# A change to a kernel

A Trainium2 kernel in raw Bass. Each change is traced through the code before it is run; then its result is given, and at the end why.

## The inputs

From the reference program:

~~~python
D_MODEL = 1024
BATCH = 1
SEQ = 128
DEPTH = 2
DEC_BATCH = 1
DEC_SEQ = 256
PAST_LEN = 128
GRID_W = 64
N_HEADS = 8
N_KV_HEADS = 2
HEAD_DIM = 64
GQA_GROUP = N_HEADS // N_KV_HEADS
AXIS_ROPE_DIM = HEAD_DIM // 2
ROPE_THETA = 10000.0
Q_BLOCK = 128
ATT_Q = N_HEADS * HEAD_DIM
ATT_KV = N_KV_HEADS * HEAD_DIM
CONV_CH = 512
CONV_K = 31
FOURIER_GROUPS = 4
FOURIER_GROUP_CH = 128
FOURIER_CH = FOURIER_GROUPS * FOURIER_GROUP_CH
SGU_GROUPS = 4
SGU_GROUP_CH = 128
SGU_CH = SGU_GROUPS * SGU_GROUP_CH
CHUNK = 128
FFN_DIM = 2816
N_SUBLAYERS = 3
N_MOD = 3 * N_SUBLAYERS
EVEN_IN = ATT_Q + 2 * ATT_KV + 2 * CONV_CH
EVEN_OUT = ATT_Q + CONV_CH
ODD_IN = FOURIER_CH + 2 * SGU_CH
ODD_OUT = FOURIER_CH + SGU_CH
N_EVEN = (DEPTH + 1) // 2
N_ODD = DEPTH // 2
RMS_EPS = 1e-6
LN_EPS = 1e-5
kernel_name = 'hybrid_diffusion_prefix_trunk_step'
_drawn_inputs = setup_inputs
def setup_inputs(seed: int = 0) -> dict:
    key = jax.random.key(seed)
    ks = jax.random.split(key, 25)
    def nrm(k, shape, s):
        return jax.random.normal(k, shape, jnp.float32) * s
    return {
        'x_prompt': nrm(ks[0], (BATCH, SEQ, D_MODEL), 1.0),
        'x_sample': nrm(ks[1], (DEC_BATCH, DEC_SEQ, D_MODEL), 1.0),
        'cache_k': nrm(ks[2], (DEC_BATCH, N_EVEN, PAST_LEN, N_KV_HEADS, HEAD_DIM), 1.0),
        'cache_v': nrm(ks[3], (DEC_BATCH, N_EVEN, PAST_LEN, N_KV_HEADS, HEAD_DIM), 1.0),
        'c': nrm(ks[4], (DEC_BATCH, D_MODEL), 1.0),
        'c_ctx': nrm(ks[5], (D_MODEL,), 1.0),
        'w_mod': nrm(ks[6], (DEPTH, D_MODEL, N_MOD * D_MODEL), 0.3 * D_MODEL ** -0.5),
        'b_mod': nrm(ks[7], (DEPTH, N_MOD * D_MODEL), 0.01),
        'norm_g': 1.0 + nrm(ks[8], (DEPTH, N_SUBLAYERS, D_MODEL), 0.05),
        'ffn_w_in': nrm(ks[9], (DEPTH, 2, D_MODEL, 2 * FFN_DIM), D_MODEL ** -0.5),
        'ffn_w_out': nrm(ks[10], (DEPTH, 2, FFN_DIM, D_MODEL), FFN_DIM ** -0.5),
        'ev_w_in': nrm(ks[11], (N_EVEN, D_MODEL, EVEN_IN), D_MODEL ** -0.5),
        'ev_w_out': nrm(ks[12], (N_EVEN, EVEN_OUT, D_MODEL), EVEN_OUT ** -0.5),
        'q_norm_g': 1.0 + nrm(ks[13], (N_EVEN, HEAD_DIM), 0.05),
        'k_norm_g': 1.0 + nrm(ks[14], (N_EVEN, HEAD_DIM), 0.05),
        'conv_w': nrm(ks[15], (N_EVEN, CONV_K, CONV_CH), CONV_K ** -0.5),
        'conv_b': nrm(ks[16], (N_EVEN, CONV_CH), 0.01),
        'conv_norm_g': 1.0 + nrm(ks[17], (N_EVEN, CONV_CH), 0.05),
        'conv_norm_b': nrm(ks[18], (N_EVEN, CONV_CH), 0.01),
        'od_w_in': nrm(ks[19], (N_ODD, D_MODEL, ODD_IN), D_MODEL ** -0.5),
        'od_w_out': nrm(ks[20], (N_ODD, ODD_OUT, D_MODEL), ODD_OUT ** -0.5),
        'sgu_norm_g': 1.0 + nrm(ks[21], (N_ODD, SGU_CH), 0.05),
        'sgu_norm_b': nrm(ks[22], (N_ODD, SGU_CH), 0.01),
        'sgu_w': nrm(ks[23], (N_ODD, SGU_GROUPS, CHUNK, CHUNK), CHUNK ** -0.5),
        'sgu_b': 1.0 + nrm(ks[24], (N_ODD, SGU_GROUPS, CHUNK), 0.01),
    }
def setup_inputs(seed=0):
    import zlib
    import numpy as np
    out = dict(_drawn_inputs(seed))
    spreads = {}
    factors = {'cache_k': 8.0,
     'cache_v': 8.0,
     'b_mod': 3.836,
     'q_norm_g': 8.0,
     'conv_b': 8.0,
     'conv_norm_g': 8.0,
     'conv_norm_b': 8.0,
     'sgu_norm_g': 8.0,
     'sgu_norm_b': 8.0,
     'sgu_b': 8.0}
    for name, (base, spread) in spreads.items():
        noise = np.random.default_rng([zlib.crc32(name.encode()), seed]).standard_normal(out[name].shape)
        drawn = base * np.exp(spread * noise) if base else spread * noise
        out[name] = __import__('jax').numpy.asarray(drawn.astype(out[name].dtype))
    for name, factor in factors.items():
        out[name] = (out[name] * factor).astype(out[name].dtype)
    return out
~~~

## The kernel

This version passes the check below. Parts that the changes do not touch are left out, as marked.

~~~python
from contextlib import ExitStack
import numpy as np
import concourse.bass as bass
import concourse.mybir as mybir
FP32 = mybir.dt.float32
F32R = mybir.dt.float32r
ALU = mybir.AluOpType
ACT = mybir.ActivationFunctionType
AX = mybir.AxisListType
P = 128
D_MODEL, CTX, LAT, PAST = 1024, 128, 256, 128
TOK = CTX + LAT
TT = TOK // P
# ... lines 14 to 17 left out
HEADS, KV_HEADS, HD = 8, 2, 64
QT = HEADS * HD // P
GRID_W, THETA = 64, 10000.0
CONV_CH, CONV_K = 512, 31
CT = CONV_CH // P
PADW = CONV_K // 2
PAD_AT = [PADW, 2 * PADW + CTX]
PAD_N = 3 * PADW + TOK
CONV_N = PAD_N - (CONV_K - 1)
CONV_AT = [0, CTX + PADW]
N_MOD = 9
# ... lines 29 to 37 stand in the diff
STEP_TILES = [1, 2, 1, 2]
UNIT = 2048
HALF = UNIT // 2
# ... lines 41 to 63 left out
B_BMOD, B_CONV_B = 0, MODT
B_CN_G, B_CN_B, B_SN_G, B_SN_B = (B_CONV_B + CT * i for i in range(1, 5))
# ... lines 66 to 68 left out
F_CH, F_LAT, F_CTX, F_N = 0, 2 * P, 2 * P + 4 * LAT, 2 * P + 4 * LAT + 2 * P
def shape_constants():
    ident = np.eye(P, dtype=np.float32)
# ... lines 72 to 87 left out
    return (ident, np.ascontiguousarray(rope, dtype=np.float32), np.ascontiguousarray(fourier, dtype=np.float32))
# ... lines 89 to 98 left out
        layer, which = FFN_OF[s]
# ... lines 100 to 118 left out
def modulation_pairs(w_mod):
    w = w_mod[0, :, 0:2 * D_MODEL].reshape(KT, P, 2, KT, P).transpose(3, 1, 0, 2, 4)
    return np.ascontiguousarray(w, dtype=np.float32).reshape(KT, P, UNIT)
def columns(*vectors):
    return np.ascontiguousarray(np.concatenate([np.asarray(v, np.float32).reshape(-1, P) for v in vectors]).T)
def modulation_rows(w_mod):
# ... lines 125 to 131 stand in the diff
            return stack.enter_context(nc.sbuf_tensor(name, shape, dt))
        def sem(name):
            return ctx.enter_context(nc.semaphore(name))
        r = ExitStack()
        w_raw = sb("w_raw", [P, RING, UNIT], stack=r)
# ... lines 137 to 139 left out
        m_raw = sb("m_raw", [P, MRING, UNIT])
# ... lines 141 to 143 left out
        ident = sb("ident", [P, P])
        ones = sb("ones", [P, P])
        ones_mean = sb("ones_mean", [P, P])
        eps = sb("eps", [P, 1])
# ... lines 148 to 156 stand in the diff
        m_shift = sb("m_shift", [P, N_SUB, KT, 2])
        m_scale = sb("m_scale", [P, N_SUB, KT, 2])
# ... lines 159 to 172 left out
        p_raw = sb("p_raw", [P, KT - MRING, UNIT], stack=r)
# ... lines 174 to 176 left out
        xt_hi = sb("xt_hi", [P, KT, TOK + 2], F32R, r)
        xt_lo = sb("xt_lo", [P, KT, TOK + 2], F32R, r)
# ... lines 179 to 186 stand in the diff
        qk_sq = sb("qk_sq", [P, QT + 1, TOK], stack=r)
        v_raw = sb("v_raw", [P, TOK], stack=r)
        rope = sb("rope", [P, R_N], stack=r)
        pick_half = sb("pick_half", [P, 2], stack=r)
        rot = sb("rot", [P, QT + 1, LAT], stack=r)
        kdup = sb("kdup", [P, KV_HEADS, TOK + PAST], stack=r)
# ... lines 193 to 203 left out
        srec = sb("srec", [P, HEADS * TT], stack=r)
# ... lines 205 to 218 left out
        ps = ctx.enter_context(nc.psum_tensor("ps", [P, 8, 512], FP32))
# ... lines 220 to 234 left out
        vec_a_in, vectors_in = sem("vec_a_in"), sem("vectors_in")
        setup = sem("setup")
        pick_ready = sem("pick_ready")
# ... lines 238 to 244 left out
        dve_self = sem("dve_self")
# ... lines 246 to 250 left out
        e_in, e_zero, sig_done, glu_done, conv_done = (
            sem(n) for n in ("e_in", "e_zero", "sig_done", "glu_done", "conv_done"))
# ... lines 253 to 256 left out
            sem(n) for n in ("swap_done", "k_roped", "roped", "e_t", "e_tc", "kdup_done", "cache_out"))
        score_done, max_done, exp_done, rec_done, prob_done, pt_done, pt_copied, pv_done = (
# ... lines 259 to 265 stand in the diff
        ln_out = sem("ln_out")
        conv_summed, v_copied, rows_ready = sem("conv_summed"), sem("v_copied"), sem("rows_ready")
# ... lines 268 to 272 left out
        def slot(u):
            return u % RING
# ... lines 275 to 287 stand in the diff
        def _(sp):
            def load_unit(u, i=0):
                sp.wait_ge(unit_done, u + 1 + RING * i)
                sp.dma_start(w_raw[:, slot(u), :].unsqueeze(1),
                             w_units[bass.ds(u + i * RING, 1)].rearrange("u p n -> p u n")).then_inc(raw_in[slot(u)], 16)
            def load_pair(k):
                sp.dma_start(first_pair(k), w_pairs[k]).then_inc(pair_in[k], 16)
            def load_tile(n, i=0):
                sp.wait_ge(tile_used, n + 1 + sum(STEP_TILES) * i)
# ... lines 297 to 299 left out
            def load_ffn(s):
                u0, n = UNIT0[s], TILE0[s]
                if s == 0:
# ... lines 303 to 305 left out
                    load_pair(2)
                    load_unit(u0 + 1)
# ... lines 308 to 314 stand in the diff
                        sp.dma_start(cond_row(cnd), src.to_broadcast([P, D_MODEL])).then_inc(rows_in, 16)
                else:
# ... lines 317 to 337 left out
            sp.dma_start(cond_raw[:], cond_cols).then_inc(cond_in, 16)
            sp.dma_start(ident[:], k_ident).then_inc(const_in, 16)
            sp.dma_start(vec_a[:], cols_a).then_inc(vec_a_in, 16)
            for h in range(2):
                half = slice(h * KT // 2, (h + 1) * KT // 2)
                sp.dma_start(x[:, half, :], x_cols[:, half, :]).then_inc(x_in[h], 16)
# ... lines 344 to 347 left out
            sp.wait_ge(a_ready, 2 * KT)
            sp.wait_ge(unit_done, RING + UNIT0[1])
            for dst, src in ((rope[:], k_rope), (ck_nat[:], cache_k[0, 0].rearrange("t g d -> t (g d)")),
                             (v_nat[:, TT, :], cache_v[0, 0].rearrange("t g d -> t (g d)"))):
# ... lines 352 to 357 stand in the diff
            for j in range(M1_UNITS):
                load_unit(u + j)
                if j == 4:
                    sp.wait_ge(a_ready, 5 * KT)
                    sp.wait_ge(unit_done, RING + u + 2)
                    sp.dma_start(ws_nat[:], sgu_w[0].rearrange("g p q -> p g q")).then_inc(o_in, 16)
                    for h in range(2):
                        sp.dma_start(o_g[:, h, :], sgu_rows[h:h + 1, :].to_broadcast([P, CONV_CH])).then_inc(rows_ready, 16)
                if j == 5:
                    sp.dma_start(fourier[:], k_fourier).then_inc(o_in, 16)
                    for g in range(CT):
                        sp.dma_start(bs[:, g, :], sgu_b[0, g:g + 1, :].to_broadcast([P, P])).then_inc(o_in, 16)
            load_ffn(5)
            for d in range(KT):
                sp.wait_ge(x_ready, KT * N_SUB + d + 1)
                sp.dma_start(y_cols[:, d, :], x[:, d, :]).then_inc(out_done, 16)
            sp.wait_ge(out_done, 16 * KT)
            sp.wait_ge(cache_out, 32)
        @block.gpsimd
        def _(pool):
            nc.gpsimd.memset(cond[:], 0.0).then_inc(setup, 1)
            nc.gpsimd.memset(ones[:], 1.0).then_inc(setup, 1)
            nc.gpsimd.memset(ones_mean[:], 1.0 / CONV_CH).then_inc(setup, 1)
            nc.gpsimd.memset(eps[:], RMS_EPS).then_inc(setup, 1)
            def add_squares(n):
                for d in range(1, ADDED if n == 1 else KT):
# ... lines 384 to 387 left out
                    nc.gpsimd.tensor_tensor(n_acc[:], first, n_sq[:, d, :], ALU.add).then_inc(acc_done, 1)
# ... lines 389 to 391 left out
            nc.gpsimd.memset(padded[:], 0.0).then_inc(e_zero, 1)
            nc.gpsimd.memset(pick_half[:], 0.0).then_inc(e_zero, 1)
            pool.wait_ge(e_zero, 2)
# ... lines 395 to 400 stand in the diff
                    if m or j > 1:
                        pool.wait_ge(ln_added, (CT - 1) * m + j - 1)
                    nc.gpsimd.tensor_tensor(sq[:, 0, :], sq[:, 0, :], sq[:, j, :], ALU.add).then_inc(ln_added, 1)
# ... lines 404 to 410 left out
        def _(act):
# ... lines 412 to 417 left out
            def split(u, i=0):
                act.wait_ge(raw_in[slot(u)], 16 * (u // RING + 1) + 16 * i)
                act.wait_ge(unit_done, u + 1 + RING * i)
                nc.scalar.activation(w_hi[:, slot(u), :], w_raw[:, slot(u), :], ACT.Copy).then_inc(hi_done, 1)
            def preload(n, func):
                nc.scalar.activation(warm[:, n:n + 1], ones[:, 0:1], func)
            def norm_stats(n):
# ... lines 425 to 436 left out
                nc.scalar.activation(stat[:, 4:4 + TT], ps[:, 0, 0:TT], ACT.Sqrt, scale=1.0 / D_MODEL,
                                     bias=eps[:]).then_inc(root_done, 1)
            def norm(n, d0=0, d1=KT):
                for d in range(d0, d1):
                    for cnd, lo, hi in SEGS:
                        act.wait_ge(full_done, 2 * (KT * n + d) + cnd + 1)
                        nc.scalar.activation(a_hi[:, d, lo:hi], n_full[:, d, lo:hi], ACT.Identity,
                                             bias=m_shift[:, n, d, cnd:cnd + 1]).then_inc(a_hi_done, 1)
            def raw_norm(n, u0):
# ... lines 446 to 448 left out
                def high(d):
                    act.wait_ge(x_ready, KT * n + d + 1)
                    for cnd, lo, hi in SEGS:
                        ins = nc.scalar.activation(xt_hi[:, d, lo:hi], x[:, d, lo:hi], ACT.Copy,
                                                   scale=m_scale[:, n, d, cnd:cnd + 1])
# ... lines 454 to 461 left out
                nc.scalar.activation(stat[:, 4:4 + TT], ps[:, SUM_BANK_RAW, 0:TT], ACT.Sqrt, scale=1.0 / D_MODEL,
                                     bias=eps[:]).then_inc(root_done, 1)
# ... lines 464 to 469 left out
            def ffn(s):
                u0, f = UNIT0[s], FFN_AT[s]
                def raw_step(t):
                    act.wait_ge(raw_scaled, RAW_AT[s] + t + 1)
                    act.wait_ge(h_ready, FT * f + t + 1)
                    for cnd, lo, hi in SEGS:
                        at = V_COLS + 4 * t + cnd
# ... lines 477 to 520 left out
            def sigmoid(n, j):
                act.wait_ge(unit_done, RING + u + n + 1)
# ... lines 523 to 534 stand in the diff
                    m = 2 * (n - 1) + h
                    tile = (QT, None, 0, 1, 2, 3)[m]
                    dst = v_raw[:] if tile is None else qk[:, tile, :]
                    src = ps[:, QKV_BANK[n] + h, 0:TOK]
                    if tile is not None:
                        nc.scalar.activation(qk_sq[:, tile, :], src, ACT.Square).then_inc(qk_sq_done, 1)
                    if tile is None:
                        nc.scalar.activation(dst, src, ACT.Copy).then_inc(qk_copied, 1)
                    else:
                        col = B_KG if tile == QT else B_QG
                        nc.scalar.activation(dst, src, ACT.Copy, scale=vec_b[:, col:col + 1]).then_inc(qk_copied, 1)
            split(u + 2)
            split(u + 3)
# ... lines 548 to 554 stand in the diff
            nc.scalar.activation(v_nat[:, 0:TT, :], ps[:, 7, P:].rearrange("p (a b) -> p a b", a=TT),
                                 ACT.Copy).then_inc(e_tc, 1)
            for g in range(KV_HEADS):
                for o in range(2):
                    nc.scalar.activation(kdup[o * HD:(o + 1) * HD, g, TOK:], ps[g * HD:(g + 1) * HD, 7, 0:PAST],
                                         ACT.Copy, scale=HD ** -0.5).then_inc(kdup_done, 1)
            split(u + 6)
            qkv_evict(3)
            preload(6, ACT.Sqrt)
            act.wait_ge(qk_ms, 1)
# ... lines 565 to 571 stand in the diff
            for g in range(KV_HEADS):
                for o in range(2):
                    nc.scalar.activation(kdup[o * HD:(o + 1) * HD, g, 0:TOK], qk[g * HD:(g + 1) * HD, QT, :],
                                         ACT.Copy, scale=HD ** -0.5).then_inc(kdup_done, 1)
            act.wait_ge(e_t, 2)
            nc.scalar.activation(k_nat[:], ps[:, 3, 0:P], ACT.Copy).then_inc(e_tc, 1)
            act.wait_ge(e_tc, 2)
            act.dma_start(new_cache_k[0, 0].rearrange("t g d -> t (g d)"), k_nat[:]).then_inc(cache_out, 16)
            act.dma_start(new_cache_v[0, 0].rearrange("t g d -> t (g d)"), v_nat[:, 0, :]).then_inc(cache_out, 16)
            sigmoid(6, 3)
            preload(9, ACT.Exp)
            def mix_high(j):
                act.wait_ge(pv_done, TT * (j + 1))
                nc.scalar.activation(a_hi[:, j, :], ps[:, 0, 0:TOK], ACT.Copy).then_inc(mix_hi, 1)
            def width(m):
                return CTX if m % TT == 0 else LAT + PAST
            def flipped_copy(m):
                if m:
                    act.wait_ge(pv_done, m)
                for h in range(2):
                    act.wait_ge(pt_done, 2 * m + h + 1)
                    nc.scalar.activation(prob_t[:, h, 0:width(m)], ps[:, 6 + h, 0:width(m)], ACT.Copy).then_inc(pt_copied, 1)
            for m in range(PAIR_STEPS):
                act.wait_ge(max_done, m + 1)
                if m == 1:
                    act.wait_ge(glu_done, CT)
                if m >= 2:
                    act.wait_ge(pt_done, 2 * (m - 1))
                for h in range(2):
                    n = 2 * m + h
                    ins = nc.scalar.activation(probs(m)[:, h, 0:width(m)], ps[:, SCORE_BANK[m % 2] + h, 0:width(m)], ACT.Exp,
                                               bias=smaxn[:, n:n + 1], scale=stat_row[:, n:n + 1], accum_out=ssum[:, n:n + 1])
                ins.then_inc(exp_done, 1)
                if m >= 4 and (m - 4) % TT == 0:
                    mix_high((m - 4) // TT)
# ... lines 607 to 619 stand in the diff
            mix_high(QT - 1)
            split(u + 9)
            def layer_norm_root(m, src):
                for j in range(CT):
                    act.wait_ge(ln_xc, CT * m + j + 1)
                    nc.scalar.activation(qk_sq[:, j, :] if m == 0 else o_sq[:, j, :], src[:, j, :],
# ... lines 626 to 630 left out
            for j in range(CT):
                act.wait_ge(ln_y, j + 1)
                nc.scalar.activation(qk[:, j, :], qk_sq[:, j, :], ACT.Silu, bias=vec_b[:, B_CN_B + j:B_CN_B + j + 1],
                                     scale=vec_b[:, B_CN_G + j:B_CN_G + j + 1]).then_inc(ln_out, 1)
                act.wait_ge(ln_out, j + 1)
                nc.scalar.activation(a_hi[:, QT + j, :], qk[:, j, :], ACT.Copy).then_inc(mix_hi, 1)
# ... lines 637 to 646 left out
            for j in range(CT):
                act.wait_ge(raw_scaled, RAW_AT[4] + j + 1)
                for cnd, lo, hi in SEGS:
                    at = V_COLS + 2 * j + cnd
# ... lines 651 to 682 left out
            for g in range(CT):
                act.wait_ge(o_four, g + 1)
                for _, lo, hi in SEGS:
                    nc.scalar.activation(a_hi[:, g, lo:hi], ps[:, FOUR_BANK[g], lo:hi], ACT.Copy,
                                         scale=float((hi - lo) * P) ** -0.5).then_inc(mix_hi, 1)
# ... lines 688 to 693 left out
        def _(dve):
            self_n = [0]
            def mark(ins):
                ins.then_inc(dve_self, 1)
                self_n[0] += 1
                return self_n[0]
            def split(u, i=0):
                dve.wait_ge(hi_done, u + 1 + RING * i)
                nc.vector.tensor_tensor(w_lo[:, slot(u), :], w_raw[:, slot(u), :], w_hi[:, slot(u), :].bitcast(FP32),
                                        ALU.subtract).then_inc(lo_done, 1)
# ... lines 704 to 724 left out
            def bias(s, which):
# ... lines 726 to 809 left out
            def ffn(s):
                u0, f, n = UNIT0[s], FFN_AT[s], TILE0[s]
                def raw_steps():
# ... lines 813 to 818 left out
                    for t in range(2):
                        dve.wait_ge(dve_self, ups[t])
                        dve.wait_ge(silu_done, FT * f + t + 1)
                        for cnd, lo, hi in SEGS:
                            at = V_COLS + 4 * t + 2 + cnd
# ... lines 824 to 849 left out
                for rounds, with_tiles in ROUNDS[s]:
                    with dve.Fori(0, rounds) as i:
                        for b in range(RING):
                            at = n + sum(STEP_TILES[:b])
# ... lines 854 to 878 left out
            dve.sem_inc(lo_done, RING)
            dve.sem_inc(tile_used, TRING)
# ... lines 881 to 887 stand in the diff
            dve.wait_ge(x_in[0], 16)
            dve.sem_inc(x_ready, KT // 2)
            for d in range(1, KT):
# ... lines 891 to 896 left out
                nc.vector.tensor_tensor(n_acc[:], n_sq[:, 0, :] if d == 1 else n_acc[:], n_sq[:, d, :],
                                        ALU.add).then_inc(first_sums, 1)
            part_copy(0)
            inverse_rms(0)
            dve.wait_ge(dve_self, biased)
# ... lines 902 to 914 left out
            for k in range(2, KT):
# ... lines 916 to 919 left out
                low(0, k)
# ... lines 921 to 927 stand in the diff
            u = UNIT0[1]
            tap_at = {}
            def taps(j, k0, k1):
                for k in range(k0, k1):
                    if k == 0:
                        ins = nc.vector.tensor_scalar(conv[:, j, :], padded[:, j, 0:CONV_N], conv_wt[:, j, 0:1],
                                                      vec_b[:, B_CONV_B + j:B_CONV_B + j + 1], ALU.mult, ALU.add)
                    else:
                        dve.wait_ge(dve_self, tap_at[j])
                        ins = nc.vector.scalar_tensor_tensor(conv[:, j, :], padded[:, j, k:k + CONV_N],
                                                             conv_wt[:, j, k:k + 1], conv[:, j, :], ALU.mult, ALU.add)
                    if k < CONV_K - 1:
                        tap_at[j] = mark(ins)
                    else:
                        ins.then_inc(conv_done, 1)
            def glu_mul(j):
                dve.wait_ge(sig_done, j + 1)
                dve.wait_ge(e_zero, 1)
                for sgm, lo, hi in SEGS:
                    ins = nc.vector.tensor_tensor(padded[:, j, PAD_AT[sgm]:PAD_AT[sgm] + hi - lo],
                                                  e_sig[:, j % 2, lo:hi], ps[:, GLU_BANK[j], lo:hi], ALU.mult)
                ins.then_inc(glu_done, 1)
# ... lines 950 to 956 stand in the diff
            taps(0, 5, 16)
            split(u + 5)
            taps(0, 16, 24)
            split(u + 6)
            taps(0, 24, 28)
            NS = 2 * TT * (QT + 1)
            dve.wait_ge(qk_stat, 1)
            nc.vector.tensor_scalar(stat[:, 0:NS], ps[:, 6, 0:NS], 1.0 / HD, RMS_EPS, ALU.mult, ALU.add).then_inc(qk_ms, 1)
            taps(0, 28, 30)
            dve.wait_ge(qk_root, 1)
            dve.wait_ge(dve_self, mark(nc.vector.reciprocal(stat_row[:, 0:NS], stat_row[:, 0:NS])))
# ... lines 968 to 972 left out
            dve.wait_ge(glu_done, 2)
# ... lines 974 to 977 left out
            def rotate(at, lo, hi, bank):
                n = hi - lo
                dve.wait_ge(swap_done, at)
                return mark(nc.vector.tensor_tensor(qk[:, lo:hi, CTX:], ps[:, bank, 0:n * LAT].rearrange("p (c b) -> p c b", c=n),
                                                    rope[:, R_SIN:R_SIN + LAT].unsqueeze(1).to_broadcast([P, n, LAT]), ALU.mult))
            def rotated(lo, hi):
                return nc.vector.tensor_tensor(qk[:, lo:hi, CTX:], qk[:, lo:hi, CTX:], rot[:, lo:hi, :], ALU.add)
            dve.wait_ge(e_in, 48)
            dve.wait_ge(qk_copied, QT + 2)
            dve.wait_ge(dve_self, cosines(0, QT))
            for i in range(2):
# ... lines 989 to 1000 stand in the diff
            glu_mul(2)
            def attention(m):
                width = CTX if m % TT == 0 else LAT + PAST
                bank = SCORE_BANK[m % 2]
                dve.wait_ge(score_done, m + 1)
                at = slice(2 * m, 2 * m + 2)
                dve.wait_ge(dve_self, mark(nc.vector.tensor_reduce(smax[:, at], ps[:, bank:bank + 2, 0:width], axis=AX.X,
                                                                   op=ALU.max)))
                nc.vector.scalar_tensor_tensor(smaxn[:, at], smax[:, at], -1.0, stat_row[:, at], ALU.mult,
                                               ALU.mult).then_inc(max_done, 1)
# ... lines 1011 to 1051 stand in the diff
                for j in range(CT):
                    for sgm, lo, hi in SEGS:
                        ins = nc.vector.tensor_tensor(dst[:, j, lo:hi], src[:, j, at[sgm]:at[sgm] + hi - lo],
                                                      ps[:, 4, lo:hi], ALU.subtract)
                    ins.then_inc(ln_xc, 1)
            def layer_norm_scale(m, sums, diag):
                dve.wait_ge(ln_stat, m + 1)
                nc.vector.tensor_scalar(stat[:, 0:TT], sums, 1.0 / CONV_CH, LN_EPS, ALU.mult, ALU.add).then_inc(ln_ms, 1)
                dve.wait_ge(ln_root, m + 1)
                dve.wait_ge(dve_self, mark(nc.vector.reciprocal(stat[:, 8:8 + TT], stat_row[:, 0:TT])))
# ... lines 1062 to 1069 left out
            for j in range(CT):
                nc.vector.tensor_tensor(qk_sq[:, j, :].rearrange("p (a b) -> p a b", a=TT),
                                        qk[:, j, :].rearrange("p (a b) -> p a b", a=TT),
                                        ps[:, 1:1 + TT, TOK:], ALU.mult).then_inc(ln_y, 1)
# ... lines 1074 to 1145 left out
        def _(pe):
            mm = nc.tensor.matmul
# ... lines 1148 to 1194 left out
            def mod_sums(k):
# ... lines 1196 to 1198 left out
                for t in range(KT):
                    j = t % 4
                    ins = mm(ps[32 * j:32 * j + 32, SUM_BANK[k % 2], 0:PAIR], cond[:, t, :],
                             first_pair(k)[:, t * PAIR:(t + 1) * PAIR], start=t < 4, stop=t >= 4)
                ins.then_inc(mod_used, 1)
            def mod_columns(k):
                pe.wait_ge(part_copied, k + 1)
# ... lines 1206 to 1212 stand in the diff
                    ins = mm(out[:, tt:tt + 1], src[:, tt * P:(tt + 1) * P], ones[:, 0:1], start=(k == 0 and tt == 0),
                             stop=last, skip_group_check=True)
                return ins
            def spread(bank, diag):
                for tt in range(TT):
                    ins = mm(ps[:, bank, tt * P:(tt + 1) * P], ones[:], diag[:, tt, :], start=True, stop=True)
# ... lines 1219 to 1281 left out
            def proj_out(u, kt0, d0, last, ready, order=range(4), beside={}):
                pe.wait_ge(lo_done, RING + u + 1)
                for n, d in enumerate(order):
                    for k in range(4):
                        if n == 0:
                            pe.wait_ge(mix_ready, ready + k + 1)
                        at = k * 4 + d
# ... lines 1289 to 1296 left out
            def proj_out_by_row(u, kt0, d0, ready):
                pe.wait_ge(lo_done, RING + u + 1)
                for k in range(4):
                    pe.wait_ge(mix_ready, ready + k + 1)
                    for d in range(4):
                        at = k * 4 + d
# ... lines 1303 to 1376 left out
            pe.wait_ge(glu_done, 1)
# ... lines 1378 to 1386 left out
            pe.wait_ge(glu_done, 2)
            swap(*SWAP_BANKS[2])
            nc.tensor.transpose(ps[:, 3, 0:P], qk[:, QT, 0:CTX], ident[:]).then_inc(e_t, 1)
            pe.wait_ge(qk_ms, 1)
            in_unit(u + 6, GLU_BANK[3])
            pe.wait_ge(glu_done, 3)
# ... lines 1393 to 1407 stand in the diff
                if m >= 2:
                    pe.wait_ge(exp_done, m - 1)
                for h in range(2):
                    o = h * HD
                    ins = mm(ps[:, SCORE_BANK[m % 2] + h, 0:keys.stop - keys.start], qk[o:o + HD, j, tt * P:(tt + 1) * P],
# ... lines 1413 to 1422 stand in the diff
                        ins = nc.tensor.transpose(ps[:, 6 + h, k * P:(k + 1) * P], probs(m)[:, h, k * P:(k + 1) * P], ident[:])
                    ins.then_inc(pt_done, 1)
            def values(m):
# ... lines 1426 to 1430 left out
                for k, v in enumerate(tiles):
                    for h in range(2):
                        ins = mm(ps[h * HD:(h + 1) * HD, 0, tt * P:(tt + 1) * P],
                                 v_nat[:, v, (j // 2) * HD:(j // 2 + 1) * HD], prob_t[:, h, k * P:(k + 1) * P],
                                 start=k == 0, stop=k == len(tiles) - 1)
# ... lines 1436 to 1451 stand in the diff
                ins.then_inc(ln_mean_done, 1)
# ... lines 1453 to 1455 left out
            def means_beside():
                pe.wait_ge(conv_summed, 1)
# ... lines 1458 to 1524 left out
            for g in range(CT):
# ... lines 1526 to 1530 left out
                for cs in range(2):
                    z = slice(g * 2 * P + cs * P, g * 2 * P + (cs + 1) * P)
                    for lt in range(2):
                        at = F_LAT + (2 * lt + cs) * LAT
# ... lines 1535 to 1551 left out
QKV_BANK = {1: 2, 2: 4, 3: 0}
# ... lines 1553 to 1558 left out
V_COLS = 16
BUSY_OPENING = 22
# ... lines 1561 to 1566 stand in the diff
_VECTORS = ["b_mod", "norm_g", "conv_b", "conv_norm_g", "conv_norm_b", "sgu_norm_g", "sgu_norm_b", "q_norm_g", "k_norm_g"]
_PROJECTIONS = ["ffn_w_in", "ffn_w_out", "ev_w_in", "ev_w_out", "od_w_in", "od_w_out"]
_OUTS = [(P, KT, TOK), (1, 1, CTX, KV_HEADS, HD), (1, 1, CTX, KV_HEADS, HD)]
def kernel(**inputs):
# ... lines 1571 to 1578 left out
    tokens = np.concatenate([np.asarray(inputs["x_prompt"])[0], np.asarray(inputs["x_sample"])[0]])
    named["x_cols"] = np.ascontiguousarray(tokens.reshape(TOK, KT, P).transpose(2, 1, 0), dtype=np.float32)
    named["cond_cols"] = columns(inputs["c_ctx"], inputs["c"])
    vectors = {n: np.asarray(inputs[n]) for n in _VECTORS}
    named["cols_a"] = columns(vectors["b_mod"][0], vectors["norm_g"])
    named["cols_b"] = columns(vectors["b_mod"][1], *(vectors[n] for n in _VECTORS[2:7]),
# ... lines 1585 to 1590 stand in the diff
        args.append(nc.dram_tensor(f"in_{name}", a.shape, mybir.dt.from_np(a.dtype), kind="ExternalInput").ap())
    for i, shape in enumerate(_OUTS):
# ... lines 1593 to 1595 left out
    y, new_cache_k, new_cache_v = (result.results[0][f"out_{i}"] for i in range(len(_OUTS)))
    y = np.ascontiguousarray(y.transpose(2, 1, 0)).reshape(1, TOK, D_MODEL)
    return y[:, :CTX], y[:, CTX:], new_cache_k, new_cache_v
~~~

## The check

Each version is built for the chip and then run in the instruction-level simulator with its race detector on. The run must end, and the outputs must be finite and agree with the reference within bounds. A version can fail by a data race, a semaphore race, a deadlock, NaN or inf, wrong values, a read of memory that it has not written, or a refusal by the build. The simulator fills memory that was never written with NaN and refuses most reads of bytes that still belong to an earlier tile.

## Change 1, to the kernel above

~~~diff
--- before.py
+++ after.py
@@ -29,9 +29,12 @@
 N_SUB = 6
 MODT = N_MOD * KT
 RMS_EPS, LN_EPS = 1e-6, 1e-5
-DVE_TILES = CT - 1
-DIAGS = 21
-LAST_DVE_TAPS = 6
+COND_GROUP = 32
+DVE_TILES = 2
+QUADS = 8
+GROUPS = 4
+PAD_W = PAD_N + 1
+QUAD_N = PAD_W - (P // COND_GROUP - 1)
 RING = 4
 MRING = 5
 TRING = 6
@@ -125,7 +128,7 @@
     w = w_mod.transpose(0, 2, 1).reshape(2 * MODT, P, D_MODEL)[FIRST_TILES:]
     return np.ascontiguousarray(w, dtype=np.float32)
 def build(nc, cache_k, cache_v, c, c_ctx, sgu_w, sgu_b, k_ident, k_rope, k_fourier, w_units, w_pairs, w_rows,
-          x_cols, cond_cols, cols_a, cols_b, conv_cols, sgu_rows, y_cols, new_cache_k, new_cache_v):
+          x_cols, cond_cols, cols_a, cols_b, conv_cols, sgu_rows, conv_quads, y_cols, new_cache_k, new_cache_v):
     ctx = ExitStack()
     with ctx:
         def sb(name, shape, dt=FP32, stack=ctx):
@@ -148,9 +151,10 @@
         vec_a = sb("vec_a", [P, A_ROWS])
         vec_b = sb("vec_b", [P, B_ROWS])
         conv_wt = sb("conv_wt", [P, CT, CONV_K])
+        quad_wt = sb("quad_wt", [P, CT - DVE_TILES, GROUPS, QUADS])
         cond = sb("cond", [P, KT, COND_ROWS])
         cond_raw = sb("cond_raw", [P, 2 * KT])
-        mod_pick = sb("mod_pick", [P, 2])
+        mod_pick = sb("mod_pick", [P, COND_GROUP])
         mod_part = sb("mod_part", [P, 2, PAIR])
         scale_bias = sb("scale_bias", [P, KT])
         mod_cols = sb("mod_cols", [P, 2 * MODT, 2])
@@ -179,8 +183,7 @@
         r.close()
         r = ExitStack()
         e_diag = sb("e_diag", [P, TT, P], stack=r)
-        tap_diag = sb("tap_diag", [P, DIAGS, P], stack=r)
-        padded = sb("padded", [P, CT, PAD_N], stack=r)
+        padded = sb("padded", [P, CT, PAD_W], stack=r)
         conv = sb("conv", [P, CT, CONV_N], stack=r)
         e_sig = sb("e_sig", [P, 2, TOK], stack=r)
         qk = sb("qk", [P, QT + 1, TOK], stack=r)
@@ -259,7 +262,9 @@
             sem(n) for n in ("score_done", "max_done", "exp_done", "rec_done", "prob_done", "pt_done", "pt_copied",
                              "pv_done"))
         mix_hi, mix_ready = sem("mix_hi"), sem("mix_ready")
-        diag_ready, tap_used = sem("diag_ready"), sem("tap_used")
+        quad_in = [sem(f"quad_in{i}") for i in range(CT - DVE_TILES)]
+        quad_ready, quad_used, quad_out, half_scaled = (
+            sem(n) for n in ("quad_ready", "quad_used", "quad_out", "half_scaled"))
         ln_mean_done, ln_xc, ln_sq, ln_stat, ln_ms, ln_root, ln_diag, ln_bc, ln_y = (
             sem(n) for n in ("ln_mean_done", "ln_xc", "ln_sq", "ln_stat", "ln_ms", "ln_root",
                              "ln_diag", "ln_bc", "ln_y"))
@@ -275,13 +280,17 @@
         def probs(m):
             return e_sig if m % 2 else prob
         def conv_sum():
-            return rot[:].rearrange("p a b -> p (a b)")[:, 0:CONV_N]
+            return padded[:, 0, 0:CONV_N]
         def mod_rows(b):
             return m_raw[:, b // 2, b % 2 * D_MODEL:(b % 2 + 1) * D_MODEL]
         def cond_row(cnd):
             return mod_rows(TRING + cnd)
         def row_products():
             return mod_rows(TRING + 2)
+        def quad_x(i):
+            return m_raw[:, i, 0:GROUPS * QUAD_N].rearrange("p (g n) -> p g n", g=GROUPS)
+        def quad_w(i):
+            return m_raw[:, 2, i * UNIT // 2:(i + 1) * UNIT // 2].rearrange("p (q c) -> p q c", c=COND_GROUP)
         def first_pair(k):
             return m_raw[:, k, :] if k < MRING else p_raw[:, k - MRING, :]
         @block.sync
@@ -308,7 +317,7 @@
                     for k in range(3, KT):
                         load_pair(k)
                     load_unit(u0 + 2)
-                    for dst, src in ((vec_b[:], cols_b), (conv_wt[:], conv_cols)):
+                    for dst, src in ((vec_b[:], cols_b), (conv_wt[:], conv_cols), (quad_wt[:], conv_quads)):
                         sp.dma_start(dst, src).then_inc(vectors_in, 16)
                     sp.wait_ge(mod_used, MRING)
                     for cnd, src in enumerate((c_ctx.unsqueeze(0), c)):
@@ -352,6 +361,15 @@
                 sp.dma_start(dst, src).then_inc(e_in, 16)
             for n in range(5, M0_UNITS):
                 load_unit(u + n)
+                if n not in QUAD_LOAD:
+                    continue
+                i = QUAD_LOAD.index(n)
+                j = QUAD_TILES[i]
+                sp.wait_ge(glu_done, j + 1)
+                for k in range(P // COND_GROUP):
+                    for g in range(GROUPS):
+                        sp.dma_start(quad_x(i)[k * COND_GROUP:(k + 1) * COND_GROUP, g, :],
+                                     padded[g * COND_GROUP:(g + 1) * COND_GROUP, j, k:k + QUAD_N]).then_inc(quad_in[i], 16)
             load_ffn(2)
             load_ffn(3)
             u = UNIT0[4]
@@ -395,6 +413,14 @@
             nc.gpsimd.memset(pick_half[0:HD, 0:1], 1.0).then_inc(e_zero, 1)
             nc.gpsimd.memset(pick_half[HD:P, 1:2], 1.0).then_inc(e_zero, 1)
             pool.wait_ge(e_zero, 4)
+            pool.wait_ge(vectors_in, 48)
+            pool.wait_ge(pick_ready, 1)
+            for i in range(CT - DVE_TILES):
+                nc.gpsimd.tensor_tensor(quad_w(i),
+                                        mod_pick[:].unsqueeze(1).to_broadcast([P, GROUPS * QUADS, COND_GROUP]),
+                                        quad_wt[:, i].rearrange("p g q -> p (g q)").unsqueeze(2)
+                                        .to_broadcast([P, GROUPS * QUADS, COND_GROUP]), ALU.mult).then_inc(quad_ready, 1)
+            pool.wait_ge(quad_ready, 2)
             def add_channel_squares(m, sq):
                 for j in range(1, CT):
                     pool.wait_ge(ln_sq, CT * m + j + 1)
@@ -523,12 +549,11 @@
                 if j >= 2:
                     act.wait_ge(glu_done, j - 1)
                 nc.scalar.activation(e_sig[:, j % 2, :], ps[:, GLU_BANK[j] + 1, 0:TOK], ACT.Sigmoid).then_inc(sig_done, 1)
-            def tap_diags(k0, k1):
-                for k in range(k0, k1):
-                    if k >= DIAGS + LAST_DVE_TAPS:
-                        act.wait_ge(tap_used, k - DIAGS - LAST_DVE_TAPS + 1)
-                    nc.scalar.activation(tap_diag[:, k % DIAGS, :], ident[:], ACT.Copy,
-                                         scale=conv_wt[:, CT - 1, k:k + 1]).then_inc(diag_ready, 1)
+            def quad_evict(i):
+                j = QUAD_TILES[i]
+                act.wait_ge(quad_used, QUADS * (i + 1))
+                nc.scalar.activation(conv[:, j, :], ps[:, 1, 0:CONV_N], ACT.Identity,
+                                     bias=vec_b[:, B_CONV_B + j:B_CONV_B + j + 1]).then_inc(quad_out, 1)
             def qkv_evict(n):
                 act.wait_ge(unit_done, RING + u + n + 1)
                 for h in range(2):
@@ -548,7 +573,6 @@
             sigmoid(0, 0)
             split(u + 4)
             qkv_evict(1)
-            tap_diags(LAST_DVE_TAPS, LAST_DVE_TAPS + 6)
             split(u + 5)
             qkv_evict(2)
             act.wait_ge(e_t, 1)
@@ -565,7 +589,6 @@
             nc.scalar.activation(stat_row[:, 0:30], stat[:, 0:30], ACT.Sqrt).then_inc(qk_root, 1)
             split(u + 7)
             sigmoid(4, 1)
-            tap_diags(LAST_DVE_TAPS + 6, LAST_DVE_TAPS + DIAGS)
             split(u + 8)
             sigmoid(5, 2)
             act.wait_ge(k_roped, 1)
@@ -607,13 +630,10 @@
                 if m:
                     flipped_copy(m - 1)
                 act.wait_ge(rec_done, m + 1)
-                for h in range(2):
-                    n = 2 * m + h
-                    ins = nc.scalar.activation(probs(m)[:, h, 0:width(m)], probs(m)[:, h, 0:width(m)], ACT.Copy,
-                                               scale=srec[:, n:n + 1])
-                ins.then_inc(prob_done, 1)
-                k = LAST_DVE_TAPS + DIAGS + m
-                tap_diags(k, min(k + 1, CONV_K))
+                nc.scalar.activation(probs(m)[:, 0, 0:width(m)], probs(m)[:, 0, 0:width(m)], ACT.Copy,
+                                     scale=srec[:, 2 * m:2 * m + 1]).then_inc(prob_done, 1)
+                if m in QUAD_OUT:
+                    quad_evict(QUAD_OUT.index(m))
             flipped_copy(PAIR_STEPS - 1)
             preload(7, ACT.Sqrt)
             act.wait_ge(pv_done, PAIR_STEPS)
@@ -881,7 +901,7 @@
             dve.sem_inc(prod_done, RING)
             dve.sem_inc(h_ready, 1)
             dve.wait_ge(const_in, 16)
-            nc.vector.tensor_reduce(mod_pick[:], ident[:].rearrange("p (a b) -> p b a", a=4)[:, 0:2, :], axis=AX.X,
+            nc.vector.tensor_reduce(mod_pick[:], ident[:].rearrange("p (a b) -> p b a", a=4), axis=AX.X,
                                     op=ALU.add).then_inc(pick_ready, 1)
             dve.wait_ge(vec_a_in, 16)
             biased = mark(nc.vector.tensor_scalar(scale_bias[:], vec_a[:, A_BMOD + KT:A_BMOD + 2 * KT], 1.0, None, ALU.add))
@@ -921,7 +941,7 @@
                 if k + 1 < KT:
                     first_modulation(k + 1)
             split(2)
-            dve.wait_ge(vectors_in, 32)
+            dve.wait_ge(vectors_in, 48)
             ffn(0)
             inverse_rms(1)
             norm(1)
@@ -950,7 +970,7 @@
             split(u + 2)
             glu_mul(0)
             split(u + 3)
-            dve.wait_ge(vectors_in, 32)
+            dve.wait_ge(vectors_in, 48)
             dve.wait_ge(glu_done, 1)
             taps(0, 0, 5)
             split(u + 4)
@@ -989,12 +1009,10 @@
                 a = rotate(i + 1, *SWAP_BANKS[i])
             dve.wait_ge(dve_self, a)
             rotated(0, QT).then_inc(roped, 1)
-            taps(1, 0, 2)
             dve.wait_ge(qk_bc, 1)
             nc.vector.tensor_tensor(qk[:, QT, :], qk[:, QT, :], ps[:, BC_BANK_K, 0:TOK], ALU.mult).then_inc(qk_normed, 1)
             dve.wait_ge(qk_normed, 1)
             a = cosines(QT, QT + 1)
-            taps(1, 2, 9)
             dve.wait_ge(dve_self, a)
             dve.wait_ge(dve_self, rotate(3, *SWAP_BANKS[2]))
             rotated(QT, QT + 1).then_inc(k_roped, 1)
@@ -1011,41 +1029,39 @@
             def reciprocals(m):
                 dve.wait_ge(exp_done, m + 1)
                 nc.vector.reciprocal(srec[:, 2 * m:2 * m + 2], ssum[:, 2 * m:2 * m + 2]).then_inc(rec_done, 1)
+            def scale_second(m):
+                width = CTX if m % TT == 0 else LAT + PAST
+                dve.wait_ge(rec_done, m + 1)
+                nc.vector.tensor_scalar(probs(m)[:, 1, 0:width], probs(m)[:, 1, 0:width], srec[:, 2 * m + 1:2 * m + 2], None,
+                                        ALU.mult).then_inc(half_scaled, 1)
             def mix_low(j, src):
                 dve.wait_ge(mix_hi, j + 1)
                 nc.vector.tensor_tensor(a_lo[:, j, :], src, a_hi[:, j, :].bitcast(FP32), ALU.subtract).then_inc(mix_ready, 1)
-            last = CT - 1
-            rest = [1, 2] * (CONV_K - 9) + [2, last] * LAST_DVE_TAPS + [2] * (9 - LAST_DVE_TAPS)
-            at = {1: 9, 2: 0, last: 0}
-            def more_taps(n):
-                for j in rest[:n]:
-                    taps(j, at[j], at[j] + 1)
-                    at[j] += 1
-                del rest[:n]
+            split(u + 8)
             dve.wait_ge(glu_done, 3)
-            split(u + 8)
-            more_taps(6)
+            taps(2, 0, 7)
             glu_mul(3)
             attention(0)
             attention(1)
             dve.wait_ge(glu_done, CT)
             for m in range(PAIR_STEPS):
                 reciprocals(m)
+                scale_second(m)
                 if m >= 4 and (m - 4) % TT == 0:
                     mix_low((m - 4) // TT, ps[:, 0, 0:TOK])
                 if 1 <= m < PAIR_STEPS - 1:
                     attention(m + 1)
-                more_taps(5)
-            assert not rest
-            dve.wait_ge(conv_done, DVE_TILES)
-            dve.wait_ge(dve_self, tap_at[last])
-            a = mark(nc.vector.tensor_tensor(conv_sum(), conv[:, 0, :], conv[:, 1, :], ALU.add))
-            dve.wait_ge(tap_used, CONV_K - LAST_DVE_TAPS)
-            b = mark(nc.vector.tensor_tensor(conv[:, last, :], conv[:, last, :], ps[:, 1, 0:CONV_N], ALU.add))
+                k = 7 + 2 * m + min(m, 3)
+                taps(2, min(k, CONV_K), min(k + 2 + (m < 3), CONV_K))
+                if m == PAIR_STEPS - 2:
+                    dve.wait_ge(conv_done, DVE_TILES)
+                    a = mark(nc.vector.tensor_tensor(conv_sum(), conv[:, 0, :], conv[:, 2, :], ALU.add))
+                    dve.wait_ge(dve_self, a)
+                    dve.wait_ge(quad_out, 1)
+                    a = mark(nc.vector.tensor_tensor(conv_sum(), conv_sum(), conv[:, 1, :], ALU.add))
             dve.wait_ge(dve_self, a)
-            dve.wait_ge(dve_self, mark(nc.vector.tensor_tensor(conv_sum(), conv_sum(), conv[:, 2, :], ALU.add)))
-            dve.wait_ge(dve_self, b)
-            nc.vector.tensor_tensor(conv_sum(), conv_sum(), conv[:, last, :], ALU.add).then_inc(conv_summed, 1)
+            dve.wait_ge(quad_out, 2)
+            nc.vector.tensor_tensor(conv_sum(), conv_sum(), conv[:, 3, :], ALU.add).then_inc(conv_summed, 1)
             mix_low(QT - 1, ps[:, 0, 0:TOK])
             def layer_norm(m, src, dst, sq, at):
                 dve.wait_ge(ln_mean_done, m + 1)
@@ -1206,7 +1222,7 @@
                 if k:
                     pe.wait_ge(first_mods, k)
                 for q in range(PAIR_TILES):
-                    ins = mm(ps[:, 7, 2 * q:2 * q + 2], mod_part[:, k % 2, q * P:(q + 1) * P], mod_pick[:], start=True, stop=True)
+                    ins = mm(ps[:, 7, 2 * q:2 * q + 2], mod_part[:, k % 2, q * P:(q + 1) * P], mod_pick[:, 0:2], start=True, stop=True)
                 ins.then_inc(cols_done, 1)
             def token_sums(out, src, k, last):
                 for tt in range(TT):
@@ -1393,15 +1409,20 @@
             pe.wait_ge(roped, 1)
             pe.wait_ge(kdup_done, 8)
             pe.wait_ge(e_tc, 2)
-            tap = [LAST_DVE_TAPS]
-            def conv_taps(n):
-                for k in range(tap[0], min(tap[0] + n, CONV_K)):
-                    pe.wait_ge(diag_ready, k - LAST_DVE_TAPS + 1)
-                    if k == LAST_DVE_TAPS:
-                        pe.wait_ge(glu_done, CT)
-                    mm(ps[:, 1, 0:CONV_N], tap_diag[:, k % DIAGS, :], padded[:, CT - 1, k:k + CONV_N], start=k == LAST_DVE_TAPS,
-                       stop=k == CONV_K - 1).then_inc(tap_used, 1)
-                    tap[0] = k + 1
+            quad = [0]
+            def conv_quads_of(n):
+                for k in range(quad[0], quad[0] + n):
+                    i, q = k // QUADS, k % QUADS
+                    if q == 0:
+                        pe.wait_ge(quad_in[i], 16 * GROUPS * (P // COND_GROUP))
+                        pe.wait_ge(quad_ready, i + 1)
+                        if i:
+                            pe.wait_ge(quad_out, i)
+                    for g in range(GROUPS):
+                        ins = mm(ps[g * COND_GROUP:(g + 1) * COND_GROUP, 1, 0:CONV_N], quad_w(i)[:, g * QUADS + q, :],
+                                 quad_x(i)[:, g, 4 * q:4 * q + CONV_N], start=q == 0, stop=q == QUADS - 1)
+                    ins.then_inc(quad_used, 1)
+                quad[0] += n
             def scores(m):
                 j, tt = m // TT, m % TT
                 keys = slice(0, CTX) if tt == 0 else slice(CTX, TOK + PAST)
@@ -1413,10 +1434,13 @@
                              kdup[o:o + HD, j // 2, keys], start=True, stop=True)
                 ins.then_inc(score_done, 1)
             def flip(m):
-                pe.wait_ge(prob_done, m + 1)
                 if m == 0:
                     pe.wait_ge(glu_done, CT)
                 for h in range(2):
+                    if h:
+                        pe.wait_ge(half_scaled, m + 1)
+                    else:
+                        pe.wait_ge(prob_done, m + 1)
                     if m:
                         pe.wait_ge(pt_copied, 2 * m + h - 1)
                     for k in range(1 if m % TT == 0 else 3):
@@ -1436,16 +1460,16 @@
                 ins.then_inc(pv_done, 1)
             scores(0)
             scores(1)
-            conv_taps(3)
+            conv_quads_of(QUADS_AT[0])
             for m in range(PAIR_STEPS):
                 if m + 2 < PAIR_STEPS:
                     scores(m + 2)
-                conv_taps(2 if m < PAIR_STEPS - 2 else 1)
+                conv_quads_of(QUADS_AT[1 + m])
                 if m:
                     values(m - 1)
                 flip(m)
             values(PAIR_STEPS - 1)
-            assert tap[0] == CONV_K
+            assert quad[0] == QUADS * (CT - DVE_TILES)
             def means(src, at):
                 for sgm, lo, hi in SEGS:
                     ins = mm(ps[:, 4, lo:hi], ones_mean[:], src[:, at[sgm]:at[sgm] + hi - lo], start=True, stop=True)
@@ -1561,6 +1585,9 @@
 IDLE_BANK, BUSY_SUMS, BUSY_SPREAD = 1, 2, 6
 SCORE_BANK = [4, 2]
 PAIR_STEPS = QT * TT
+QUADS_AT = [4, 1, 1, 1, 1, 0, 2, 1, 1, 1, 1, 1, 1]
+QUAD_OUT = [4, 11]
+QUAD_TILES, QUAD_LOAD = [1, 3], [8, 10]
 SUM_BANK = [6, 4]
 BC_BANK = [(5, 5), (4, 5)]
 _INS = ["cache_k", "cache_v", "c", "c_ctx", "sgu_w", "sgu_b"]
@@ -1585,6 +1612,10 @@
                               *(np.tile(vectors[n], 2) for n in _VECTORS[7:]))
     named["conv_cols"] = np.ascontiguousarray(np.asarray(inputs["conv_w"])[0].reshape(CONV_K, CT, P).transpose(2, 1, 0))
     named["sgu_rows"] = np.ascontiguousarray(np.concatenate([vectors["sgu_norm_g"], vectors["sgu_norm_b"]]))
+    taps = np.zeros((QUADS * 4, CONV_CH), np.float32)
+    taps[:CONV_K] = np.asarray(inputs["conv_w"])[0]
+    quads = taps.reshape(QUADS, 4, CT, GROUPS, COND_GROUP).transpose(1, 4, 2, 3, 0).reshape(P, CT, GROUPS, QUADS)
+    named["conv_quads"] = np.ascontiguousarray(quads[:, QUAD_TILES])
     arrays, args = {}, []
     for name, a in named.items():
         arrays[f"in_{name}"] = a
~~~

### Trace

1. Hunks in order.
- Constants: `DVE_TILES` 3 to 2; `QUADS`, `GROUPS`, `PAD_W`, `QUAD_N` added, `DIAGS` dropped.
- `build` gains `conv_quads`; `quad_wt` is new; `mod_pick` grows to 32 columns; `tap_diag` goes; `padded` widens by one column.
- Semaphores `quad_in[2]`, `quad_ready`, `quad_used`, `quad_out`, `half_scaled` replace `diag_ready`, `tap_used`.
- `conv_sum` moves from `rot` to `padded[:, 0]`; `quad_x`, `quad_w` alias `m_raw[0..2]`.
- SP: a third DMA on `vectors_in`; 16 shifted copies per quad tile. Pool builds `quad_w`.
- ACT: `quad_evict` replaces `tap_diags`; it scales only probability half 0. DVE scales half 1, has a new tap schedule and sum order.
- PE: `conv_quads_of` in bank 1; `flip` waits per half. Host: `conv_quads` array.

2. Shapes. `PAD_N` = 45+384 = 429, `PAD_W` = 430, `QUAD_N` = 427, `CONV_N` = 399. `quad_x` uses 4·427 = 1708 of 2048 words. The source slice `k:k+QUAD_N` ends at 430 for k=3, inside `PAD_W`; the moving slice ends at 28+399 = 427. `quad_w(i)` is 1024 words viewed as 32 by 32. 399 fp32 columns fit one bank. All sit inside their buffers.

3. Is the arithmetic the same convolution? Partition 32k+c of `quad_x` holds channel 32g+c shifted by k. `mod_pick[p,b]`, now summed over all four `a`, is 1 where p mod 32 = b. The host transpose `(1, 4, 2, 3, 0)` puts (k, c) on partitions, then tile, g, q, with tap 4q+k. `g q` flattens to g·8+q, the index in `quad_w(i)[:, g * QUADS + q, :]`. Thus output 32g+c' sums w[4q+k]·x[n+4q+k]. Tap 31 is zero, and column 429 is zeroed by the Pool memset. `quad_evict` adds `B_CONV_B + j` once. The modulation path still takes `mod_pick[:, 0:2]`, the same two columns. `conv_quads` follows `sgu_rows` in both the `named` order and the signature.

4. Accumulation. Four matmuls write `ps[g*32:(g+1)*32, 1, ...]`, each in its own quadrant, with `start=q == 0`. The Trainium skill's PSUM page says a first matmul clears bits over the bank times the quadrants written, so the four groups do not clear one another. Contraction starts at partition 0 with 128 rows and output starts are 0/32/64/96, which is legal.

5. Can bank 1 still be in use when quads begin, now that the `glu_done, CT` wait before the taps is gone? `QKV_BANK[3]` = 0 uses banks 0 and 1; their eviction gives `qk_copied`, which DVE awaits in full before `roped`, and PE awaits `roped`. PE has already waited `glu_done, 3`. Tile 3's gate is the possible late one: `in_unit(u + 6, GLU_BANK[3])` follows `wait_ge(qk_ms, 1)`, the release of bank 6, and `flip(0)`, which writes 6 and 7, waits `glu_done, CT`. That places it at 6/7, though the `GLU_BANK` line itself is left out. Between the two quad tiles PE waits `quad_out, i`, so ACT has finished reading. The later normalisation columns in bank 1 follow DVE's `quad_out, 2`.

6. PE counts: `QUADS_AT` sums to 16. Four are issued first, then m=0..3 reach 8, m=4 none, m=5 reaches 10, and m=11 reaches 16. `PAIR_STEPS` is 12 and there are 13 entries. `quad_evict(0)` at ACT m=4 needs 8, issued at PE m=3. PE m=5 needs `quad_out` 1, while ACT m=4 needs only PE work through m=3 plus `rec_done` 5. `scores(7)` at PE m=5 needs exp 5, which ACT reaches after the eviction. ACT m=11 evicts after PE's m=11 quad, which PE issues before it waits for step 11's probabilities. No cycle appears.

7. SP progress: the first quad load follows `load_unit(u+8)` and waits `glu_done` 2. DVE's tile-1 product needs units already loaded. The second follows u+10, which needs unit u+6 done, then `glu_done` 4; `glu_mul(3)` precedes `attention(0)` on DVE and needs no later SP load. DVE's `split(u + 8)` now precedes the `glu_done, 3` wait; ACT's `split(u + 8)` comes before `sigmoid(5, 2)`, so it arrives. Each `quad_in[i]` takes 16 DMAs, 256 in all, and the wait is 16·4·4 = 256, the full count.

8. DVE taps for tile 2: 0–6 first; m=0 takes 7–9, m=1 10–12, m=2 13–15, m=3 16–17, m=9 28–29, m=10 tap 30, m=11 none. `conv_done` gets tile 2 at m=10, just before its wait of 2. Tile 0's tap 30 lies in lines left out; the passing wait of three depended on it. `conv_sum` overwrites `padded[:, 0]` after those taps; quad DMAs read only tiles 1 and 3. The sums wait on `dve_self` and on `quad_out` 1, then 2.

9. Split scaling: `scale_second` waits `rec_done, m + 1`; `exp_done` sits on half 1's Exp, so its input has landed. `flip` waits `half_scaled, m + 1` before transposing half 1. The next Exp into the same buffer waits `pt_done, 2 * (m - 1)`, which lies after that flip. Every half keeps its producer wait and its reuse guard.

10. `vectors_in` now totals 48; the two printed DVE waits and Pool's use 48. A wait of 32 elsewhere could be met by partial DMAs, since increments of concurrent DMAs mix; none is printed. ACT's bias read follows DVE through `glu_done`.

11. `m_raw[0..2]` is the modulation tile ring. Before: Pool builds after its wait on `e_zero`, behind its `add_squares(1)`, and SP copies after `glu_done`, both after DVE's `ffn(0)`. After: could `load_ffn(2)` overwrite `quad_x` while PE reads? `load_tile` waits only `tile_used`, which says nothing of quads. Input widths give 7 units and output rows 4, so u+7..u+10 are output projections; the next `load_unit` needs unit u+7 done. PE runs that after all quads, and the Trainium skill's TensorE page has matmuls completing in program order. Whether a unit load precedes the first tile load is in lines left out.

12. Space: tap storage of 10752 bytes goes in the attention region; outside it 256+120 bytes are added. The other regions' totals cannot be formed.

13. No printed line gives a fault. The riskiest access is `quad_x` inside the tile ring, closed for its load by `glu_done` and `quad_in`, and for its reuse by unit_done if unit loads lead in `load_ffn`. The remaining doubt is that order and any unseen `vectors_in` wait. The forecast is a pass.

Verdict before the run: it passes the check (chance of passing: 77 in 100).

### Result

The version passed the check. It also gave the right result on a Trainium2 chip.

## Why change 1 passed

A near version failed with a data race:

~~~text
RaceCondition: Single-core race (core 0)
READ(padded) without proper synchronization with prior op WRITE(padded) which is DVE instruction #348, but this READ is only synchronized with DVE instructions through #346.
Prior Instruction I-2938 : DVE TensorTensor wait:S[e_zero]>=1 out=[dt.float32@padded_set+875:[[1720, 128], [1, 128]]] in=[dt.float32@e_sig_set:[[768, 128], [1, 128]], dt.float32@ps_set+2048:[[4096, 128], [1, 128]]] op=AluOpType.mult 
[cut]
~~~

From that version to this one:

~~~diff
--- before.py
+++ after.py
@@ -1039,4 +1039,5 @@
                 nc.vector.tensor_tensor(a_lo[:, j, :], src, a_hi[:, j, :].bitcast(FP32), ALU.subtract).then_inc(mix_ready, 1)
             split(u + 8)
+            dve.wait_ge(glu_done, 3)
             taps(2, 0, 7)
             glu_mul(3)
@@ -1418,6 +1419,4 @@
                         if i:
                             pe.wait_ge(quad_out, i)
-                        else:
-                            pe.wait_ge(glu_done, CT)
                     for g in range(GROUPS):
                         ins = mm(ps[g * COND_GROUP:(g + 1) * COND_GROUP, 1, 0:CONV_N], quad_w(i)[:, g * QUADS + q, :],
~~~

The easiest break is tile 2's first taps. `glu_mul(2)` writes `padded[:, 2]`, and `taps(2, 0, 7)` reads it on the same VectorE queue. For `k == 0`, `taps` has no wait of its own, and `split(u + 8)` waits only on `hi_done`. The line that holds is `dve.wait_ge(glu_done, 3)`, since `glu_done` is raised by the last segment of each `glu_mul`.

The near version lacked that line. The other difference, a PE wait on `glu_done, CT` that the passing version drops, orders no VectorE read. The message names a DVE write at `padded_set+875`. A row stride of 1720 is 4·430, and 875 = 2·430 + 15, so the write is the context segment of `glu_mul(2)`. The READ is synchronized only through #346, while the write is #348. The reader is cut off, but of the printed reads of `padded` only tile 2's taps touch that slice: the quad DMAs read tiles 1 and 3, and the sums read tile 0.

The rule is in the Trainium skill's VectorE page: the drain does not make a same-engine read-after-write safe, and a semaphore removes the hazard. The page's measurements also found one intervening VectorE operation enough, and `split(u + 8)` is one here, but the race detector asks for the wait. In the kernel before the change the same wait stood ahead of `split(u + 8)` and `more_taps(6)`, whose list includes tile 2. The change moved the split, put `taps(2, 0, 7)` in and kept the wait between producer and reader. The chip also gave the right result; no chip run of the near version is shown.

The trace in hindsight. The forecast was right, but the deciding hazard was not tested: step 7 cites the `glu_done, 3` wait only for progress, and step 8 counts the taps without asking what orders `taps(2, 0, 7)` after `glu_mul(2)`. Steps 3 to 9 do close the quad path's main risks outside the tile ring, which step 11 takes up.

Step 3 is false in "now summed over all four `a`": the earlier reduce summed all four too; it kept 2 columns, and now all 32 are kept.

Steps 5, 8 and 11 rest partly on left-out lines: `GLU_BANK`, tile 0's tap 30, and the order in `load_ffn`. Step 10 leaves unseen `vectors_in` waits open. The pass settles those doubts for this version.

To carry over. When taps or other VectorE reads are moved close behind a VectorE write of the same buffer, check that a wait that covers the write's last segment, or an explicit drain, still stands between them; program order on that engine is not enough.
